# A change to a kernel

A Trainium2 kernel in Tile for eight cores. Each change is traced through the code before it is run; then its result is given, and at the end why.

## The inputs

From the reference program:

~~~python
D_MODEL = 2048
BATCH = 1
SEQ = 256
DEPTH = 2
PLE_DIM = 256
D_A = D_MODEL // 2
A_GROUPS = 8
CONV_A_WIDTH = 31
D_B = D_MODEL // 2
RG_HEADS = 8
RG_HEAD_DIM = D_B // RG_HEADS
CONV_B_WIDTH = 4
RG_C = 8.0
SB_HEADS = 16
SB_HEAD_DIM = D_MODEL // SB_HEADS
BLOCK_Q = 128
D_FF = 4 * D_MODEL
N_EVEN = (DEPTH + 1) // 2
N_ODD = DEPTH // 2
EPS = 1e-6
D_IN_REC = 2 * D_A + 2 * D_B
kernel_name = "hybrid_conformer_rglru_stickbreaking_trunk"
_drawn_inputs = setup_float32
def setup_float32(seed: int = 0) -> dict:
    key = jax.random.key(0)
    ks = jax.random.split(key, 32)
    f32 = jnp.float32
    nrm = lambda k, shape, fan_in: jax.random.normal(k, shape, f32) * (fan_in ** -0.5)
    gain = lambda k, shape: 1.0 + 0.05 * jax.random.normal(k, shape, f32)
    small = lambda k, shape: 0.02 * jax.random.normal(k, shape, f32)
    a_c = jax.random.uniform(ks[16], (N_EVEN, D_B), f32, 0.9, 0.999)
    a0 = a_c ** (1.0 / RG_C)
    rg_lambda = jnp.log(a0) - jnp.log1p(-a0)
    return {
        "x": jax.random.normal(ks[0], (BATCH, SEQ, D_MODEL), f32),
        "p": jax.random.normal(ks[1], (DEPTH, BATCH, SEQ, PLE_DIM), f32),
        "norm_mix_g": gain(ks[2], (DEPTH, D_MODEL)),
        "norm_mlp_g": gain(ks[3], (DEPTH, D_MODEL)),
        "norm_ple_g": gain(ks[4], (DEPTH, D_MODEL)),
        "norm_f_g": gain(ks[5], (D_MODEL,)),
        "w_in_rec": nrm(ks[6], (N_EVEN, D_MODEL, D_IN_REC), D_MODEL),
        "conv_a_w": nrm(ks[7], (N_EVEN, CONV_A_WIDTH, D_A), CONV_A_WIDTH),
        "conv_a_b": small(ks[8], (N_EVEN, D_A)),
        "ln_a_g": gain(ks[9], (N_EVEN, D_A)),
        "ln_a_b": small(ks[10], (N_EVEN, D_A)),
        "conv_b_w": nrm(ks[11], (N_EVEN, CONV_B_WIDTH, D_B), CONV_B_WIDTH),
        "conv_b_b": small(ks[12], (N_EVEN, D_B)),
        "w_rg_a": nrm(ks[13], (N_EVEN, RG_HEADS, RG_HEAD_DIM, RG_HEAD_DIM), RG_HEAD_DIM),
        "b_rg_a": small(ks[14], (N_EVEN, D_B)),
        "w_rg_x": nrm(ks[15], (N_EVEN, RG_HEADS, RG_HEAD_DIM, RG_HEAD_DIM), RG_HEAD_DIM),
        "b_rg_x": small(ks[17], (N_EVEN, D_B)),
        "rg_lambda": rg_lambda,
        "w_out_rec": nrm(ks[18], (N_EVEN, D_A + D_B, D_MODEL), D_A + D_B),
        "w_qkv": nrm(ks[19], (N_ODD, D_MODEL, 3 * D_MODEL), D_MODEL),
        "w_o_attn": nrm(ks[20], (N_ODD, D_MODEL, D_MODEL), D_MODEL),
        "w_mlp_up": nrm(ks[21], (DEPTH, D_MODEL, D_FF), D_MODEL),
        "w_mlp_down": nrm(ks[22], (DEPTH, D_FF, D_MODEL), D_FF),
        "w_ple_proj": nrm(ks[23], (DEPTH, PLE_DIM, D_MODEL), PLE_DIM),
        "w_ple_gate": nrm(ks[24], (DEPTH, D_MODEL, D_MODEL), D_MODEL),
    }
def setup_float32(seed=0):
    import zlib
    import numpy as np
    out = dict(_drawn_inputs(seed))
    spreads = {}
    factors = {'norm_ple_g': 7.326, 'conv_a_b': 3.157, 'ln_a_b': 6.832, 'b_rg_a': 52.824, 'b_rg_x': 29.04}
    for name, (base, spread) in spreads.items():
        noise = np.random.default_rng([zlib.crc32(name.encode()), seed]).standard_normal(out[name].shape)
        drawn = base * np.exp(spread * noise) if base else spread * noise
        out[name] = __import__('jax').numpy.asarray(drawn.astype(out[name].dtype))
    for name, factor in factors.items():
        out[name] = (out[name] * factor).astype(out[name].dtype)
    return out
def setup_inputs():
    return {k: jnp.asarray(v).astype(jnp.bfloat16) for k, v in setup_float32(0).items()}
~~~

## The kernel

This version passes the check below.

~~~python
from concourse import mybir
import concourse.bass as bass
from concourse import masks
ACT = mybir.ActivationFunctionType
ALU = mybir.AluOpType
AX = mybir.AxisListType
BF = mybir.dt.bfloat16
F32 = mybir.dt.float32
C8 = ("core_a", "core_b", "hbm")
G8 = [list(range(8))]
EPS = 1e-6
def input_shard_spec():
    return {
        "x": (None, None, "core_a"),
        "norm_mix_g": (None, "core_a"),
        "w_in_rec": (None, "core_a", ("core_b", "hbm")),
        "norm_mlp_g": (None, C8),
        "norm_ple_g": (None, C8),
        "norm_f_g": (C8,),
        "conv_a_w": (None, None, C8),
        "conv_a_b": (None, C8),
        "ln_a_g": (None, C8),
        "ln_a_b": (None, C8),
        "conv_b_w": (None, None, C8),
        "conv_b_b": (None, C8),
        "w_rg_a": (None, C8, None, None),
        "b_rg_a": (None, C8),
        "w_rg_x": (None, C8, None, None),
        "b_rg_x": (None, C8),
        "rg_lambda": (None, C8),
        "w_out_rec": (None, None, C8),
        "w_o_attn": (None, None, C8),
        "w_mlp_up": (None, None, C8),
        "w_ple_proj": (None, None, C8),
        "w_ple_gate": (None, None, C8),
    }
class K:
    def __init__(self, tc, ins, outs, pools, cc):
        self.tc, self.nc, self.ins, self.outs = tc, tc.nc, ins, outs
        self.p, self.pmm, self.ptp, self.psm, self.pacc = pools
        self.cc = cc
        self.wq = []
        self.gate = None
        self.stream = []
        self.semi = 0
    def t(self, shape, dt, name, tag=None):
        return self.p.tile(shape, dt, name=name, tag=tag or name)
    def ps(self, name, dt=F32, pool=None):
        pool = pool or self.pmm
        n = 512 if dt == F32 else 1024
        return pool.tile([128, n], dt, name=name, tag=pool.name)
    def mm(self, out, lhsT, rhs, first=True, last=True):
        return self.nc.tensor.matmul(out, lhsT=lhsT, rhs=rhs, start=first, stop=last)
    def after(self, d, prev):
        self.tc.add_manual_dep(
            d.ins, prev.ins.name,
            mybir.DependencyInfo(mybir.DependencyClass.Sync, mybir.DependencyReason.DATA),
            reason="weight stream order")
    def wload(self, out, in_, inflight=4):
        d = self.nc.sync.dma_start(out=out, in_=in_)
        if self.gate is not None:
            self.after(d, self.gate)
        if len(self.wq) >= inflight:
            self.after(d, self.wq[-inflight])
        self.wq.append(d)
        return d
    def add(self, name, tag, shape, src, store, pieces=4):
        st = {}
        kk = shape[1] // pieces
        for i in range(pieces):
            def go(i=i):
                if i == 0:
                    st["w"] = self.t(shape, BF, name, tag=tag) if tag is None or isinstance(tag, str) else tag
                    store.append(st["w"])
                a, b = i * kk, (i + 1) * kk
                self.wload(st["w"][:, a:b], src(a, b) if callable(src) else src[:, a:b])
            self.stream.append(go)
    def extra(self, fn):
        self.stream.append(fn)
    def pump(self, n):
        for _ in range(min(n, len(self.stream))):
            self.stream.pop(0)()
    def wload2(self, out, in_, n=4):
        kk = out.shape[1] // n
        for i in range(n):
            self.wload(out[:, i * kk:(i + 1) * kk], in_[:, i * kk:(i + 1) * kk])
    def sem(self):
        s = self.cc.sems[self.semi]
        self.semi += 1
        return s
    def gather(self, dst, src):
        s = self.sem()
        inc = self.cc.remote_dma_broadcast_einops(dst, src, remote_sem=s, repeat="R p f -> S p R f")
        self.cc.wait_inc(s, inc, acquire=[dst])
    def a2a(self, dst, src):
        s = self.sem()
        inc = self.cc.remote_dma_broadcast_einops(dst, src, remote_sem=s, rearrange="R p S f -> S p R f")
        self.cc.wait_inc(s, inc, acquire=[dst])
def kernel(tc, ins, outs):
    nc = tc.nc
    with (
        tc.sbuf_pool(name="sb", bufs=1) as p,
        tc.tile_pool(name="mm", bufs=4, space=bass.MemoryType.PSUM) as pmm,
        tc.tile_pool(name="tp", bufs=1, space=bass.MemoryType.PSUM) as ptp,
        tc.tile_pool(name="sm", bufs=1, space=bass.MemoryType.PSUM) as psm,
        tc.tile_pool(name="acc", bufs=2, space=bass.MemoryType.PSUM) as pacc,
    ):
        def mk(shape, dt, name):
            return p.tile(shape, dt, name=name, tag=name)
        XA = [mk([128, 8, 256], BF, f"xa{h}") for h in range(2)]
        XB = [mk([128, 8, 256], BF, f"xb{h}") for h in range(2)]
        RS = [mk([128, 8, 256], BF, f"rs{h}") for h in range(2)]
        BW = mk([128, 16, 256], BF, "bw")
        WQ = [mk([128, 16, 256], BF, f"wq{i}") for i in range(2)]
        P0 = mk([128, 8, 256], BF, "p0")
        XST = mk([128, 8, 2], F32, "xst")
        LNS = [mk([128, 8, 2], F32, f"lns{h}") for h in range(2)]
        ST = {(n, h): mk([128, 8, 1], F32, f"st{n}{h}") for n in ("h1", "h2", "h3", "h4", "h5", "h6") for h in range(2)}
        shared = [t[:] for t in XA + XB + RS + LNS + WQ + [BW, P0, XST]] + [t[:] for t in ST.values()]
        with tc.collective(replica_groups=G8, shared_outs=shared, sems=44) as cc:
            with tc.manual_schedule():
                body(K(tc, ins, outs, (p, pmm, ptp, psm, pacc), cc), XA, XB, RS, LNS, ST, BW, WQ, P0, XST)
def body(k, XA, XB, RS, LNS, ST, BW, WQ, P0, XST):
    nc, tc, ins = k.nc, k.tc, k.ins
    V, A, P, T = nc.vector, nc.scalar, nc.gpsimd, nc.tensor
    H2 = range(2)
    x = ins["x"]
    xn = k.t([128, 2, 1024], BF, "xn", tag="wqkv2")
    lam = k.t([128, 1], BF, "lam")
    prow0 = k.t([8, 128], BF, "prow0")
    prowA = k.t([35, 128], BF, "prowA")
    k.wload(xn[:, 0, :], x[0, 0:128, :])
    A.dma_start(out=lam[:], in_=ins["rg_lambda"].rearrange("o n -> n o"))
    A.dma_start(out=prow0[:], in_=ins["norm_mix_g"][0, :].rearrange("(r n) -> r n", n=128))
    A.dma_start(out=prowA[0:31, :], in_=ins["conv_a_w"][0])
    k.wload(xn[:, 1, :], x[0, 128:256, :])
    A.dma_start(out=prowA[31:35, :], in_=ins["conv_b_w"][0])
    identb = k.t([128, 128], BF, "identb")
    identf = k.t([128, 128], F32, "identf")
    onesb = k.t([128, 1], BF, "onesb")
    onesc = k.t([128, 1], F32, "onesc")
    onesm = k.t([128, 256], F32, "onesm")
    lneps = k.t([128, 2], F32, "lneps")
    mlow = k.t([128, 128], F32, "mlow")
    mupp = k.t([128, 128], F32, "mupp")
    masks.make_identity(nc, identb[:])
    wcount = [0]
    def warmup(n):
        wcount[0] += 1
        warm = k.ps(f"warm{wcount[0]}", F32, k.psm)
        for _ in range(n):
            k.mm(warm[:, 0:128], identb[:], identb[:])
    warmup(10)
    V.tensor_copy(identf[:], identb[:])
    V.memset(onesb[:], 1.0)
    V.memset(onesc[:], 1.0)
    V.memset(onesm[:], 1.0)
    V.memset(lneps[:, 0:1], 0.0)
    V.memset(lneps[:, 1:2], EPS / 8)
    neghalf = k.t([128, 1], F32, "neghalf")
    negone = k.t([128, 1], F32, "negone")
    V.memset(neghalf[:], -0.5)
    V.memset(negone[:], -1.0)
    yaP = k.t([128, 30 + 256], BF, "yaP")
    xrP = k.t([128, 4 + 256], BF, "xrP")
    V.memset(yaP[:, 0:30], 0.0)
    V.memset(xrP[:, 0:4], 0.0)
    winv = ins["w_in_rec"][0].rearrange("(k q) n -> q k n", q=128)
    win = [k.t([128, 4, 1024], BF, f"win{i}", tag=f"up{i + 2}") for i in H2]
    for kk in range(8):
        k.wload(win[kk // 4][:, kk % 4, :], winv[:, kk, :])
    prowB = k.t([6, 128], BF, "prowB")
    prowG = k.t([10, 128], BF, "prowG")
    xo = k.t([128, 2, 256], BF, "xo")
    pn = k.t([128, 2, 2, 256], BF, "pn", tag="jk")
    wpj = [k.t([128, 2, 256], BF, f"wpj{l}") for l in range(2)]
    wrg = k.t([128, 2, 128], BF, "wrg")
    gfb = k.t([128, 256], BF, "gfb")
    for i, nme in enumerate(["conv_a_b", "ln_a_g", "ln_a_b", "conv_b_b", "b_rg_a", "b_rg_x"]):
        P.dma_start(out=prowB[i:i + 1, :], in_=ins[nme][:, :])
    P.dma_start(out=wrg[:, 0, :], in_=ins["w_rg_a"][0, 0])
    P.dma_start(out=wrg[:, 1, :], in_=ins["w_rg_x"][0, 0])
    def wcol(src, name, store, tag=None):
        k.add(name, tag, [128, 16, 256], src.rearrange("(k q) n -> q k n", q=128), store)
    wout, up, dn, wg, wqkv, wo = [], ([], []), ([], []), [], [], []
    wcol(ins["w_out_rec"][0], "wout", wout, tag=BW)
    k.pump(3)
    pid = nc.sync.partition_id()
    own = (pid % 4) * 256
    def wup(l, store):
        for j in range(4):
            k.add(f"up{l}_{j}", f"up{j}", [128, 16, 256], ins["w_mlp_up"][l].rearrange("(k q) n -> q k n", q=128)[:, :, j * 256:(j + 1) * 256], store)
    def wdown0(store):
        v = ins["w_mlp_down"][0].rearrange("(k q) n -> q k n", q=128)
        for j in range(4):
            k.add(f"dn0_{j}", f"dn{j}", [128, 8, 512], lambda a, b, j=j: v[:, bass.ds(pid * 8 + a, b - a), j * 512:(j + 1) * 512], store)
    def wdown1(store):
        v = ins["w_mlp_down"][1].rearrange("(R u q) n -> q R u n", R=8, q=128)
        for j in range(4):
            k.add(f"dn1_{j}", f"dn{j}", [128, 16, 256], lambda a, b, j=j: v[:, a % 8:a % 8 + b - a, 2 * j + a // 8, bass.ds(pid * 256, 256)], store)
    k.extra(lambda: nc.sync.dma_start(out=prowG[8:10, :], in_=ins["norm_mix_g"][1, bass.ds(own, 256)].rearrange("(c n) -> c n", n=128)))
    k.extra(lambda: nc.sync.dma_start(out=xo[:], in_=x[0, :, bass.ds(own, 256)].rearrange("(h t) n -> t h n", t=128)))
    wup(0, up[0])
    wdown0(dn[0])
    wcol(ins["w_ple_gate"][0], "wg0", wg)
    for l in range(2):
        k.extra(lambda l=l: k.wload(pn[:, l], ins["p"][l, 0].rearrange("(h t) n -> t h n", t=128)))
        k.extra(lambda l=l: k.wload(wpj[l][:], ins["w_ple_proj"][l].rearrange("(k q) n -> q k n", q=128)))
    qkvv = ins["w_qkv"][0].rearrange("(k q) (g n) -> q k g n", q=128, g=3)
    for g in range(3):
        k.add(f"wqkv{g}", WQ[g] if g < 2 else None, [128, 16, 256], qkvv[:, :, g, bass.ds(pid * 256, 256)], wqkv)
    wcol(ins["w_o_attn"][0], "wo", wo)
    wup(1, up[1])
    wdown1(dn[1])
    wcol(ins["w_ple_gate"][1], "wg1", wg, tag=BW)
    c8 = k.t([128, 2], F32, "c8")
    xs = k.t([128, 4], F32, "xs")
    xsp = k.t([128, 2], F32, "xsp")
    rx = k.t([128, 2], F32, "rx")
    junk = k.t([128, 512], BF, "junk", tag="part0")
    junk2 = k.t([128, 512], BF, "junk2", tag="part1")
    A.activation(c8[:, 0:1], lam[:], ACT.Softplus, scale=-1.0)
    def xsq(h):
        A.activation(junk[:, 0:512], xn[:, h, 0:512], ACT.Square, scale=8192 ** -0.5, accum_out=xs[:, 2 * h:2 * h + 1])
    def xstat(h):
        V.scalar_tensor_tensor(junk2[:], xn[:, h, 512:1024], 1.0 / 8192, xn[:, h, 512:1024], op0=ALU.mult, op1=ALU.mult, accum_out=xs[:, 2 * h + 1:2 * h + 2])
    for h in H2:
        xstat(h)
    groups = [(V, 0, 4), (A, 4, 4)]
    pxt = [k.ps(f"pxt{b}", BF, k.pacc) for b in H2]
    def xtrans(h):
        for b, (_, k0, n) in enumerate(groups):
            for i in range(n):
                kk = k0 + i
                T.transpose(pxt[b][:, i * 256 + h * 128:i * 256 + h * 128 + 128], xn[:, h, kk * 128:(kk + 1) * 128], identb[:])
    g0 = k.t([128, 8], F32, "g0")
    parAb = k.t([128, 35], BF, "parAb")
    pt = k.ps("pt0", BF, k.ptp)
    xtrans(0)
    T.transpose(pt[:, 0:8], prow0[:], identb[0:8, 0:8])
    xtrans(1)
    V.tensor_copy(g0[:], pt[:, 0:8])
    dga = k.t([128, 31, 128], BF, "dga", tag="wo")
    dgb = k.t([128, 4, 128], BF, "dgb")
    dgt = k.t([128, 2], BF, "dgt")
    def diags(dst, a, n):
        P.affine_select(out=dst, in_=parAb[:, a:a + n].unsqueeze(2).to_broadcast([128, n, 128]), compare_op=ALU.is_equal, fill=0.0, base=0, pattern=[[0, n], [-1, 128]], channel_multiplier=1)
    xT = k.t([128, 8, 256], BF, "xT", tag="wg0")
    for i in range(4):
        for b, (e, k0, n) in enumerate(groups):
            kk = k0 + i
            src = pxt[b][:, i * 256:(i + 1) * 256]
            if e is V:
                V.tensor_scalar(xT[:, kk, :], src, g0[:, kk:kk + 1], None, op0=ALU.mult)
            else:
                A.activation(xT[:, kk, :], src, ACT.Copy, scale=g0[:, kk:kk + 1])
    xsq(0)
    xsq(1)
    V.tensor_scalar(c8[:, 1:2], c8[:, 0:1], -4.0, None, op0=ALU.mult)
    V.tensor_scalar(c8[:, 0:1], c8[:, 0:1], 4.0, None, op0=ALU.mult)
    A.activation(dgt[:, 1:2], lam[:], ACT.Exp, scale=0.0)
    def bcast(val, name, n=1, pool=None):
        pb = k.ps("pb_" + name, F32, pool or k.psm)
        for i in range(n):
            k.mm(pb[:, i * 128:(i + 1) * 128], val[:, i:i + 1].to_broadcast([128, 128]), identf[:])
        return pb
    pu = [[k.ps(f"pu{h}{c}") for c in range(2)] for h in H2]
    upay = k.t([128, 2, 8, 128], BF, "upay", tag="dn3")
    UR = [RS[h][:].rearrange("p r n -> p (r n)")[:, 0:1024].rearrange("p (r n) -> p r n", r=8) for h in H2]
    def umm(h, kk):
        for c in range(2):
            k.mm(pu[h][c][:], xT[:, kk, h * 128:(h + 1) * 128], win[kk // 4][:, kk % 4, c * 512:(c + 1) * 512], kk == 0, kk == 7)
    def usend(h):
        A.activation(upay[:, h, 4:8, :].rearrange("p s n -> p (s n)"), pu[h][1][:], ACT.Copy, scale=rx[:, h:h + 1])
        k.gate = V.tensor_scalar(upay[:, h, 0:4, :].rearrange("p s n -> p (s n)"), pu[h][0][:], rx[:, h:h + 1], None, op0=ALU.mult)
        s = k.sem()
        inc = k.cc.remote_dma_broadcast_einops(UR[h], upay[:, h], remote_sem=s, rearrange="R p S f -> S p R f")
        k.cc.wait_inc(s, inc, acquire=[UR[h]])
    for h, kk in ((0, 0), (1, 0), (0, 1), (1, 1)):
        umm(h, kk)
    pt2 = k.ps("pt2", BF, k.psm)
    T.transpose(pt2[:, 0:35], prowA[:], identb[0:35, 0:35])
    V.tensor_copy(parAb[:], pt2[:, 0:35])
    for h in H2:
        V.scalar_tensor_tensor(xsp[:, h:h + 1], xs[:, 2 * h:2 * h + 1], EPS / 8, xs[:, 2 * h + 1:2 * h + 2], op0=ALU.add, op1=ALU.add)
    k.gather(XST[:], xsp[:])
    diags(dgb[:], 31, 4)
    diags(dga[:, 0:16], 0, 16)
    V.tensor_reduce(xs[:, 0:2], XST[:].rearrange("p r s -> p s r"), op=ALU.add, axis=AX.X)
    P.tensor_tensor(rx[:], xs[:, 0:2], neghalf[:].to_broadcast([128, 2]), op=ALU.pow)
    diags(dga[:, 16:31], 16, 15)
    for h, kk in ((0, 2), (1, 2), (0, 3), (0, 4), (1, 3), (0, 5), (0, 6), (0, 7)):
        umm(h, kk)
    usend(0)
    k.pump(3)
    parB = k.t([128, 6], F32, "parB")
    parG = k.t([128, 10], F32, "parG")
    parH = k.t([128, 6], F32, "parH")
    pt = k.ps("pt1", BF, k.ptp)
    T.transpose(pt[:, 0:6], prowB[:], identb[0:6, 0:6])
    V.tensor_copy(parB[:], pt[:, 0:6])
    V.tensor_scalar(parH[:], parB[:], 0.5, None, op0=ALU.mult)
    for kk in range(4, 7):
        umm(1, kk)
    def pc(i):
        return parB[:, i:i + 1] if i < 6 else parG[:, i - 6:i - 5]
    ya = [k.t([128, 128], F32, f"ya{h}") for h in H2]
    yq = [k.t([128, 128], BF, f"yq{h}") for h in H2]
    lnp = [k.t([128, 2], F32, f"lnp{h}") for h in H2]
    buf = {n: k.t([128, 256], F32, n, tag=t) for n, t in (("sg", "as0"), ("xcf", "ap0"), ("sA", "am1"), ("sB", "gk1"), ("th", "gk0"), ("gq", "gt1"), ("gr", "gt0"), ("hs", "ap1"), ("rg1", "as1"))}
    rg0 = k.t([128, 256], F32, "rg0", tag="part0")
    xcb = k.t([128, 256], BF, "xcb")
    hc = [slice(0, 128), slice(128, 256)]
    def B(n, h):
        return buf[n][:, hc[h]]
    pra, prr, pcb, pca, pgt = {}, {}, {}, {}, {}
    def recv(h):
        prr[h] = k.ps(f"prr{h}", F32, k.pacc)
        pra[h] = k.ps(f"pra{h}", F32, k.pacc)
        def turned(dst, g):
            for i in range(2):
                k.mm(dst, UR[h][:, g + 4 * i, :], identb[:], i == 0, i == 1)
        turned(prr[h][:, 0:128], 2)
        V.tensor_copy(xrP[:, 4 + h * 128:132 + h * 128], prr[h][:, hc[0]])
        pga = k.ps(f"pga{h}", F32, k.psm)
        turned(pga[:, 0:128], 1)
        A.activation(B("sg", h), pga[:, 0:128], ACT.Tanh, scale=0.5)
        turned(pra[h][:, 0:128], 0)
        turned(pra[h][:, 256:384], 3)
    def gated(h):
        V.scalar_tensor_tensor(yaP[:, 30 + h * 128:158 + h * 128], B("sg", h), 1.0, pra[h][:, 0:128], op0=ALU.add, op1=ALU.mult)
    def conv_b(h):
        pcb[h] = k.ps(f"pcb{h}")
        for i in range(4):
            k.mm(pcb[h][:, 0:128], dgb[:, i, :], xrP[:, h * 128 + i + 1:h * 128 + i + 129], i == 0, i == 3)
        V.tensor_scalar(xcb[:, hc[h]], pcb[h][:, 0:128], pc(3), None, op0=ALU.add)
        A.copy(B("gr", h), pra[h][:, 256:384])
        A.activation(B("xcf", h), pcb[h][:, 0:128], ACT.Identity, scale=0.5, bias=parH[:, 3:4])
    def conv_a(h, a, b):
        if a == 0:
            pca[h] = k.ps(f"pca{h}")
        for i in range(a, b):
            k.mm(pca[h][:, 0:128], dga[:, i, :], yaP[:, h * 128 + i:h * 128 + i + 128], i == 0, i == 30)
    def gates(h, part=None, ps=None):
        if part != 1:
            ps = k.ps(f"pgt{h}")
            for j in range(2):
                k.mm(ps[:, hc[j]], wrg[:, j, :], xcb[:, hc[h]])
        if part == 0:
            return ps
        A.activation(rg0[:, hc[h]], ps[:, hc[0]], ACT.Tanh, scale=0.5, bias=parH[:, 4:5])
        A.activation(B("sA", h), rg0[:, hc[h]], ACT.Exp, scale=c8[:, 1:2], bias=c8[:, 1:2])
        A.activation(B("th", h), rg0[:, hc[h]], ACT.Tanh, scale=c8[:, 0:1], bias=c8[:, 0:1])
        A.activation(B("rg1", h), ps[:, hc[1]], ACT.Tanh, scale=0.5, bias=parH[:, 5:6])
    def gelu_a(h):
        V.scalar_tensor_tensor(B("gq", h), B("gr", h), 0.044715, B("gr", h), op0=ALU.mult, op1=ALU.mult)
        V.scalar_tensor_tensor(B("gq", h), B("gq", h), 1.0, B("gr", h), op0=ALU.add, op1=ALU.mult)
    def gelu_p(h):
        P.tensor_tensor(B("gq", h), B("gr", h), B("gr", h), op=ALU.mult)
        P.tensor_scalar(B("gq", h), B("gq", h), 0.044715, 1.0, op0=ALU.mult, op1=ALU.add)
        P.tensor_tensor(B("gq", h), B("gq", h), B("gr", h), op=ALU.mult)
    def gelu_t(h):
        A.activation(B("gq", h), B("gq", h), ACT.Tanh, scale=0.7978845608028654)
    def lru(h, i):
        if i == 1:
            V.scalar_tensor_tensor(B("xcf", h), B("rg1", h), 1.0, B("xcf", h), op0=ALU.add, op1=ALU.mult)
            return
        V.tensor_tensor(B("sB", h), B("sA", h), B("sA", h), op=ALU.mult)
        V.scalar_tensor_tensor(B("th", h), B("sB", h), 1.0, B("th", h), op0=ALU.add, op1=ALU.mult)
    def root(h):
        A.activation(dgt[:, 1:2], lam[:], ACT.Sqrt, scale=0.0)
        A.activation(B("th", h), B("th", h), ACT.Sqrt)
        A.activation(dgt[:, 0:1], lam[:], ACT.Exp, scale=0.0)
    def scan(h):
        V.tensor_tensor(B("xcf", h), B("xcf", h), B("th", h), op=ALU.mult)
        V.tensor_tensor_scan(B("hs", h), B("sA", h), B("xcf", h), buf["hs"][:, 127:128] if h else 0.0, op0=ALU.mult, op1=ALU.add)
    ypay = [k.t([128, 2, 128], BF, f"ypay{h}", tag=f"pay{h}") for h in H2]
    def ymul(h):
        V.scalar_tensor_tensor(B("gr", h), B("gq", h), 1.0, B("gr", h), op0=ALU.add, op1=ALU.mult)
        V.scalar_tensor_tensor(ypay[h][:, 1, :], B("gr", h), 0.5, B("hs", h), op0=ALU.mult, op1=ALU.mult)
    def conv_ev(h):
        V.tensor_scalar(ya[h][:], pca[h][:, 0:128], 0.5, pc(0), op0=ALU.mult, op1=ALU.add)
        V.tensor_tensor(yq[h][:], ya[h][:], ya[h][:], op=ALU.mult)
    def ln_send(h):
        pl = k.ps(f"pls{h}")
        k.mm(pl[:, 0:1], ya[h][:], onesc[:])
        k.mm(pl[:, 1:2], yq[h][:], onesb[:])
        k.gate = V.scalar_tensor_tensor(lnp[h][:], pl[:, 0:2], 1.0 / 1024, lneps[:], op0=ALU.mult, op1=ALU.add)
        k.gather(LNS[h][:], lnp[h][:])
    s_ = [k.t([128, 2], F32, f"lnr{h}") for h in H2]
    q_ = [k.t([128, 1], F32, f"lnq{h}") for h in H2]
    m_ = [k.t([128, 1], F32, f"lnm{h}") for h in H2]
    z_ = [k.t([128, 128], F32, f"lnz{h}") for h in H2]
    pln = {}
    lnv = [k.t([128, 128], F32, f"lnv{h}", tag=f"hT{h}b") for h in H2]
    def ln_col(h, i, val, pool):
        pln[h, i] = k.ps(f"pln{h}{i}", F32, pool)
        k.mm(pln[h, i][:, 0:128], val.to_broadcast([128, 128]), identf[:])
    def ln_a(h):
        V.tensor_reduce(s_[h][:], LNS[h][:].rearrange("p r s -> p s r"), op=ALU.add, axis=AX.X)
        V.scalar_tensor_tensor(m_[h][:], s_[h][:, 0:1], s_[h][:, 0:1], s_[h][:, 1:2], op0=ALU.mult, op1=ALU.subtract)
        V.tensor_scalar(m_[h][:], m_[h][:], -1.0, EPS, op0=ALU.mult, op1=ALU.max)
        P.tensor_tensor(q_[h][:], m_[h][:], neghalf[:], op=ALU.pow)
        ln_col(h, 0, s_[h][:, 0:1], k.ptp)
    def ln_b(h):
        ln_col(h, 1, q_[h][:, 0:1], k.psm)
    def ln_z(h):
        z = z_[h]
        V.tensor_tensor(z[:], z[:], pln[h, 1][:, 0:128], op=ALU.mult)
        A.activation(B("sg", h), z[:], ACT.Tanh, bias=parH[:, 2:3], scale=parH[:, 1:2])
    def ln_c(h):
        V.tensor_tensor(z_[h][:], ya[h][:], pln[h, 0][:, 0:128], op=ALU.subtract)
    def ln_o(h):
        z, v = z_[h], lnv[h]
        V.tensor_scalar(v[:], z[:], parH[:, 1:2], parH[:, 2:3], op0=ALU.mult, op1=ALU.add)
        k.gate = V.scalar_tensor_tensor(ypay[h][:, 0, :], B("sg", h), 1.0, v[:], op0=ALU.add, op1=ALU.mult)
    def ysend(h):
        k.gather(XA[h][:], ypay[h][:].rearrange("p c t -> p (c t)"))
    umm(1, 7)
    usend(1)
    k.pump(4)
    recv(0)
    gated(0)
    P.dma_start(out=prowG[0:4, :], in_=ins["norm_mlp_g"].rearrange("l (c n) -> (l c) n", n=128))
    P.dma_start(out=prowG[4:8, :], in_=ins["norm_ple_g"].rearrange("l (c n) -> (l c) n", n=128))
    masks.make_lower_triangular(nc, mlow[:], 1.0, diag=False)
    conv_b(0)
    conv_a(0, 0, 10)
    gates(0)
    conv_a(0, 10, 24)
    gelu_a(0)
    gelu_t(0)
    recv(1)
    lru(0, 0)
    conv_a(0, 24, 31)
    conv_ev(0)
    gated(1)
    root(0)
    ln_send(0)
    lru(0, 1)
    conv_b(1)
    k.pump(4)
    conv_a(1, 0, 8)
    ps_g = gates(1, 0)
    scan(0)
    conv_a(1, 8, 22)
    ln_a(0)
    ymul(0)
    ln_c(0)
    gates(1, 1, ps_g)
    gelu_p(1)
    conv_a(1, 22, 31)
    ln_b(0)
    conv_ev(1)
    ln_z(0)
    ln_send(1)
    hT = [k.t([128, 2, 128], F32, f"hT0_{h}", tag=f"hT{h}a") for h in H2]
    pto = k.ps("pto", BF, k.pacc)
    for h in H2:
        for c in range(2):
            T.transpose(pto[:, h * 256 + c * 128:h * 256 + (c + 1) * 128], xo[:, h, c * 128:(c + 1) * 128], identb[:])
    pt = k.ps("pt3", BF, k.pacc)
    T.transpose(pt[:, 0:10], prowG[:], identb[0:10, 0:10])
    ln_o(0)
    ysend(0)
    k.pump(2)
    warmup(16)
    lru(1, 0)
    root(1)
    ln_a(1)
    lru(1, 1)
    ln_c(1)
    V.tensor_copy(parG[:], pt[:, 0:10])
    scan(1)
    V.tensor_copy(hT[0][:].rearrange("p c t -> p (c t)"), pto[:, 0:256])
    gelu_t(1)
    ln_b(1)
    ln_z(1)
    ymul(1)
    ln_o(1)
    ysend(1)
    V.tensor_copy(hT[1][:].rearrange("p c t -> p (c t)"), pto[:, 256:512])
    V.tensor_scalar(mupp[:], mlow[:], -1.0, 1.0, op0=ALU.mult, op1=ALU.add)
    pT = [k.t([128, 2, 256], BF, f"pT{l}") for l in range(2)]
    projT = k.t([128, 2, 256], F32, "projT")
    projK = k.t([128, 2, 256], F32, "projK")
    projG = k.t([128, 2, 256], F32, "projG")
    def p_trans(l):
        pt = k.ps(f"ptp{l}", BF, k.ptp)
        for c in range(2):
            for h in H2:
                T.transpose(pt[:, c * 256 + h * 128:c * 256 + h * 128 + 128], pn[:, l, h, c * 128:(c + 1) * 128], identb[:])
        V.tensor_copy(pT[l][:].rearrange("p c t -> p (c t)"), pt[:, 0:512])
    def p_proj(l):
        ps = k.ps(f"pj{l}")
        for j in range(2):
            for kk in range(2):
                if l == 0:
                    k.mm(ps[:, j * 256:(j + 1) * 256], wpj[0][:, kk, j * 128:(j + 1) * 128], pT[0][:, kk, :], kk == 0, kk == 1)
                else:
                    k.mm(ps[:, j * 256:(j + 1) * 256], pT[1][:, kk, j * 128:(j + 1) * 128], wpj[1][:, kk, :], kk == 0, kk == 1)
        A.copy((projT, projK)[l][:].rearrange("p c t -> p (c t)"), ps[:, 0:512])
    def p_gain():
        for h in H2:
            V.tensor_tensor(projG[:, h, :], projK[:, h, :], gfb[:], op=ALU.mult)
    GM = {"h1": 6, "h2": 10, "h3": 14, "h4": 8, "h5": 12}
    def scaled(h, nm):
        hg = k.t([128, 2, 128], F32, f"hg{nm}{h}", tag=f"hg{h}")
        for c in range(2):
            A.activation(hg[:, c, :], hT[h][:, c, :], ACT.Copy, scale=pc(GM[nm] + c))
        return hg
    def send_c(h, nm, c, delta, dst, hg, st):
        if c == 0:
            st["pay"] = k.t([128, 2, 128], BF, f"pay{nm}{h}", tag=f"pay{h}")
            st["new"] = k.t([128, 2, 128], F32, f"hT{nm}{h}", tag=f"hT{h}" + ("b" if nm in ("h1", "h3", "h5") else "a"))
            st["sq"] = k.t([128, 2, 128], BF, f"sq{nm}{h}", tag=f"sq{h}")
        pay, new, sq = st["pay"], st["new"], st["sq"]
        d = V.scalar_tensor_tensor(pay[:, c, :], delta, pc(GM[nm] + c), hg[:, c, :], op0=ALU.mult, op1=ALU.add)
        if c == 0:
            k.gate = d
        else:
            k.gather(dst[:], pay[:].rearrange("p c t -> p (c t)"))
        V.tensor_tensor(new[:, c, :], delta, hT[h][:, c, :], op=ALU.add)
        d = A.activation(sq[:, c, :], new[:, c, :], ACT.Square)
        if c == 1:
            hT[h] = new
            sqs[h] = sq, d
    def send(h, nm, delta, dst, hg):
        st = {}
        for c in range(2):
            send_c(h, nm, c, delta[c], dst, hg, st)
    sqs = [None, None]
    def stats(h, nm):
        sq, k.gate = sqs[h]
        pl = k.ps(f"pst{nm}{h}", F32, k.psm)
        for c in range(2):
            k.mm(pl[:, 0:1], sq[:, c, :], onesb[:], c == 0, c == 1)
        sp = k.t([128, 1], F32, f"sp{nm}{h}", tag=f"sp{h}")
        V.tensor_scalar(sp[:], pl[:, 0:1], 1.0 / 2048, EPS / 8, op0=ALU.mult, op1=ALU.add)
        k.gather(ST[nm, h][:], sp[:])
    hls = {}
    def tokpow(h, nm, e, name):
        m = k.t([128, 1], F32, f"ms{nm}{h}", tag=f"ms{h}")
        V.tensor_reduce(m[:], ST[nm, h][:].rearrange("p r s -> p (r s)"), op=ALU.add, axis=AX.X)
        r = k.t([128, 1], F32, f"{name}{nm}{h}", tag=f"{name}{h}")
        P.tensor_tensor(r[:], m[:], (neghalf if e == -0.5 else negone)[:], op=ALU.pow)
        hl = k.t([128, 2], BF, f"{name}hl{nm}{h}", tag=f"{name}hl{h}")
        P.tensor_copy(hl[:, 0:1], r[:])
        P.tensor_tensor(hl[:, 1:2], r[:], hl[:, 0:1], op=ALU.subtract)
        hls[h, nm] = hl
        return r
    def rstd_of(h, nm):
        return tokpow(h, nm, -0.5, "rstd")
    def bc_sb(val, h, nm):
        pb = k.ps("pb_" + nm + str(h), F32, k.psm)
        for i in range(2):
            k.mm(pb[:, 0:128], hls[h, nm][:, i:i + 1].to_broadcast([128, 128]), identb[:], i == 0, i == 1)
        b = k.t([128, 128], F32, f"bc{nm}{h}", tag=f"bc{h}")
        A.copy(b[:], pb[:, 0:128])
        return b
    def bc3(b, n):
        return b[:].unsqueeze(1).to_broadcast([128, n, 128])
    def colmm(h, w, X, name, mid=None):
        ps = [k.ps(f"{name}{c}") for c in range(2)]
        for c in range(2):
            for kk in range(16):
                k.mm(ps[c][:, 0:128], w[:, kk, c * 128:(c + 1) * 128], X(kk), kk == 0, kk == 15)
                if mid and c == 1 and kk == 7:
                    mid()
        return [q[:, 0:128] for q in ps]
    def xk(buf, h):
        return lambda kk: buf[h][:, kk // 2, (kk % 2) * 128:(kk % 2) * 128 + 128]
    def xy(buf, h):
        return lambda kk: buf[h][:, kk % 8, (kk // 8) * 128:(kk // 8) * 128 + 128]
    hid = {}
    def upu(l, h, u, mid=None):
        X = xk(XB, h)
        if (l, h) not in hid:
            hid[l, h] = k.t([128, 8, 128], BF, f"hid{l}{h}", tag=f"hid{h}")
        j, m = divmod(u, 2)
        ps = k.ps(f"pup{l}{h}{u}")
        for kk in range(16):
            k.mm(ps[:, 0:128], up[l][j][:, kk, m * 128:(m + 1) * 128], X(kk), kk == 0, kk == 15)
            if kk == 7 and mid:
                mid()
        r = k.t([128, 128], F32, f"rel{l}{h}{u}", tag=f"rel{u % 2}")
        A.activation(r[:], ps[:, 0:128], ACT.Relu)
        V.tensor_tensor(hid[l, h][:, u, :], r[:], r[:], op=ALU.mult)
    part = {}
    evac = {}
    prev = {}
    def dnu(l, h, u, mid=None):
        if (l, h) not in part:
            part[l, h] = P0[:].rearrange("p r n -> p (r n)").rearrange("p (m t) -> p m t", m=16) if h == 0 else k.t([128, 16, 128], BF, f"part{l}{h}", tag=f"part{h}")
        j, o = u // 2, (u % 2) * 2
        w = lambda m, kk: dn[l][j][:, kk, (o + m) * 128:(o + m + 1) * 128]
        if u == 0:
            pss = [k.ps(f"pdn{l}{h}{u}{m}") for m in range(2)]
            for m, kk in [(0, i) for i in range(7)] + [(1, i) for i in range(7)] + [(0, 7), (1, 7)]:
                k.mm(pss[m][:, 0:128], w(m, kk), hid[l, h][:, kk, :], kk == 0, kk == 7)
            for m in range(2):
                V.tensor_tensor(part[l, h][:, m, :], pss[m][:, 0:128], inv[h][:], op=ALU.mult)
            return
        ps = k.ps(f"pdn{l}{h}{u}")
        for m in range(2):
            for kk in range(8):
                k.mm(ps[:, m * 128:(m + 1) * 128], w(m, kk), hid[l, h][:, kk, :], kk == 0, kk == 7)
            if m == 0 and mid:
                mid()
        prev[l, h] = evac.get((l, h))
        evac[l, h] = V.tensor_tensor(part[l, h][:, 2 * u:2 * u + 2, :], ps[:, 0:256].rearrange("p (m t) -> p m t", m=2), bc3(inv[h], 2), op=ALU.mult)
    HG = [[BW[:, 0:8, :], BW[:, 8:16, :], RS[0][:, :, :], P0[:, :, :]],
          [WQ[i][:, c * 8:(c + 1) * 8, :] for i in range(2) for c in range(2)]]
    acc = {}
    def hsend(h, j):
        k.gather(HG[h][j], hid[1, h][:, 2 * j:2 * j + 2, :].rearrange("p u t -> p (u t)"))
    def dcol(h, j, c):
        if (h, c) not in acc:
            acc[h, c] = k.ps(f"pD{h}{c}", F32, k.pacc)
        for i in range(16):
            R, u = i % 8, i // 8
            k.mm(acc[h, c][:, 0:128], dn[1][j][:, i, c * 128:(c + 1) * 128], HG[h][j][:, R, u * 128:(u + 1) * 128], j == 0 and i == 0, j == 3 and i == 15)
        if j == 3:
            t = k.t([128, 128], F32, f"dl{h}{c}", tag=f"lnz{c}")
            V.tensor_tensor(t[:], acc[h, c][:, 0:128], inv[h][:], op=ALU.mult)
            if c == 0:
                acc[h] = {}
            send_c(h, "h5", c, t[:], XA[h], hg5[h], acc[h])
    hg5 = {}
    def rs_send(l, h):
        k.gate = prev[l, h]
        k.a2a(RS[h][:], part[l, h][:, :, :].rearrange("p (r c) t -> p r (c t)", r=8))
    def rs_sum(l, h):
        ps = [k.ps(f"prs{l}{h}{c}") for c in range(2)]
        for c in range(2):
            for r in range(8):
                k.mm(ps[c][:, 0:128], identb[:], RS[h][:, r, c * 128:(c + 1) * 128], r == 0, r == 7)
        return [q[:, 0:128] for q in ps]
    vals = {}
    def prep(h, nm, e=-0.5):
        vals[h, nm] = tokpow(h, nm, e, "rstd" if e == -0.5 else "inv")
    def stage_B(h):
        hg = scaled(h, "h1")
        ps = colmm(h, wout[0], xy(XA, h), f"pB{h}")
        send(h, "h1", ps, XB[h], hg)
    inv = {}
    def invb(h, nm):
        inv[h] = bc_sb(vals[h, nm], h, nm)
    def after_mlp(l, h, nm):
        hg = scaled(h, nm)
        ps = rs_sum(l, h)
        send(h, nm, ps, XA[h], hg)
    rbs = {}
    def rb(h, nm):
        r = vals[h, nm]
        rbs[h, nm] = (r, bc_sb(r, h, nm))
    def stage_gate0(h):
        hg = scaled(h, "h3")
        prep(h, "h2")
        ps = colmm(h, wg[0], xk(XA, h), f"pE{h}", mid=lambda: rb(h, "h2"))
        t = k.t([128, 2, 128], F32, f"gt{h}")
        b = rbs[h, "h2"][1]
        for c in range(2):
            V.tensor_tensor(t[:, c, :], ps[c], b[:], op=ALU.mult)
            A.activation(t[:, c, :], t[:, c, :], ACT.Sigmoid)
        for c in range(2):
            V.tensor_tensor(t[:, c, :], t[:, c, :], projT[:, c, h * 128:(h + 1) * 128], op=ALU.mult)
        send(h, "h3", [t[:, 0, :], t[:, 1, :]], XB[h], hg)
    qT = [k.t([128, 2, 128], BF, f"qT{h}") for h in H2]
    kT = k.t([128, 2, 256], BF, "kT")
    vv = [k.t([128, 256], BF, f"vv{h}") for h in H2]
    def stage_q(h):
        prep(h, "h3")
        psq = colmm(h, wqkv[0], xk(XB, h), f"pq{h}")
        rb(h, "h3")
        for c in range(2):
            V.tensor_tensor(qT[h][:, c, :], psq[c], rbs[h, "h3"][1][:], op=ALU.mult)
    def stage_k(h):
        psk = colmm(h, wqkv[1], xk(XB, h), f"pk{h}")
        for c in range(2):
            V.tensor_tensor(kT[:, c, h * 128:(h + 1) * 128], psk[c], rbs[h, "h3"][1][:], op=ALU.mult)
    pvs = {}
    def stage_v(h, a, b):
        X = xk(XB, h)
        if a == 0:
            pvs[h] = k.ps(f"pv{h}")
        for kk in range(a, b):
            k.mm(pvs[h][:, 0:256], X(kk), wqkv[2][:, kk, :], kk == 0, kk == 15)
        if b == 16:
            A.activation(vv[h][:], pvs[h][:, 0:256], ACT.Copy, scale=rbs[h, "h3"][0][:])
    att = {}
    def attn_scores(h):
        nk = (h + 1) * 128
        ps = k.ps(f"pz{h}")
        for c in range(2):
            k.mm(ps[:, c * nk:(c + 1) * nk], qT[h][:, c, :], kT[:, c, 0:nk])
        s = k.t([128, 2, nk], F32, f"as{h}")
        m = k.t([128, 2, nk], F32, f"am{h}")
        sc = 1.0 / 128 ** 0.5
        z = ps[:, 0:2 * nk]
        A.activation(m[:].rearrange("p c n -> p (c n)"), z, ACT.Sigmoid, scale=-sc)
        A.activation(s[:].rearrange("p c n -> p (c n)"), z, ACT.Sigmoid, scale=sc)
        d = slice(nk - 128, nk)
        V.tensor_tensor(m[:, :, d], m[:, :, d], bc3(mupp, 2), op=ALU.max)
        V.tensor_tensor(s[:, :, d], s[:, :, d], bc3(mlow, 2), op=ALU.mult)
        pr = k.t([128, 2, nk], F32, f"ap{h}")
        V.memset(pr[:, :, nk - 1:nk], 1.0)
        for c in range(2):
            V.tensor_tensor_scan(pr[:, c, 0:nk - 1][:, ::-1], m[:, c, 1:nk][:, ::-1], onesm[:, 0:nk - 1], 1.0, op0=ALU.mult, op1=ALU.mult)
        w = k.t([128, 2, nk], BF, f"aw{h}")
        V.tensor_tensor(w[:], s[:], pr[:], op=ALU.mult)
        att[h] = w
    def attn_wt(h):
        w = att[h]
        nb = h + 1
        pt = k.ps(f"pwt{h}", BF, k.ptp)
        for c in range(2):
            for b in range(nb):
                o = (c * nb + b) * 128
                T.transpose(pt[:, o:o + 128], w[:, c, b * 128:(b + 1) * 128], identb[:])
        wT = k.t([128, 2 * nb, 128], BF, f"wT{h}")
        k.gate = A.copy(wT[:].rearrange("p b t -> p (b t)"), pt[:, 0:2 * nb * 128])
        att[h] = wT
    def attn_out(h):
        wT = att[h]
        nb = h + 1
        po = k.ps(f"po{h}")
        for c in range(2):
            for b in range(nb):
                k.mm(po[:, c * 128:(c + 1) * 128], vv[b][:, c * 128:(c + 1) * 128], wT[:, c * nb + b, :], b == 0, b == nb - 1)
        pay = k.t([128, 2, 128], BF, f"opay{h}", tag=f"pay{h}")
        V.tensor_copy(pay[:].rearrange("p c t -> p (c t)"), po[:, 0:256])
        k.gather(XA[h][:], pay[:].rearrange("p c t -> p (c t)"))
    def stage_wo(h):
        hg = scaled(h, "h4")
        ps = colmm(h, wo[0], xk(XA, h), f"pH{h}")
        send(h, "h4", ps, XB[h], hg)
    h5 = [None, None]
    h5g = [None, None]
    def turn(h):
        pt = k.ps(f"ph5{h}", F32, k.ptp)
        for c in range(2):
            T.transpose(pt[:, c * 128:(c + 1) * 128], hT[h][:, c, :], identf[:])
        h5[h] = k.t([128, 256], F32, f"h5{h}")
        A.copy(h5[h][:], pt[:, 0:256])
        h5g[h] = k.t([128, 256], F32, f"h5g{h}")
        V.tensor_tensor(h5g[h][:], h5[h][:], gfb[:], op=ALU.mult)
    def stage_gate1(h):
        X = xk(XA, h)
        s = k.t([128, 256], F32, f"gk{h}")
        u = k.t([128, 256], F32, f"as{h}_k", tag=f"as{h}")
        pay = k.t([128, 256], BF, f"fpay{h}", tag=f"pay{h}")
        sp = k.t([128, 3], F32, f"sp6{h}")
        jk = k.t([128, 256], BF, f"jk{h}", tag="jk")
        prep(h, "h5")
        r = vals[h, "h5"]
        def tail(c):
            cs = slice(c * 128, (c + 1) * 128)
            V.tensor_tensor(s[:, cs], s[:, cs], projK[:, h, cs], op=ALU.mult)
            V.tensor_tensor(s[:, cs], s[:, cs], h5[h][:, cs], op=ALU.add)
        for c in range(2):
            cs = slice(c * 128, (c + 1) * 128)
            ps = k.ps(f"pK{h}{c}")
            for kk in range(16):
                k.mm(ps[:, 0:128], X(kk), wg[1][:, kk, cs], kk == 0, kk == 15)
            A.activation(s[:, cs], ps[:, 0:128], ACT.Sigmoid, scale=r[:])
            V.tensor_tensor(u[:, cs], s[:, cs], projG[:, h, cs], op=ALU.mult)
            V.tensor_tensor(pay[:, cs], u[:, cs], h5g[h][:, cs], op=ALU.add)
            if c == 0:
                tail(0)
        k.gather(XB[h][:], pay[:])
        tail(1)
        return h, s, sp, jk
    def gate1_stats(h, s, sp, jk):
        for c in range(2):
            cs = slice(c * 128, (c + 1) * 128)
            A.activation(jk[:, cs], s[:, cs], ACT.Square, scale=2048 ** -0.5, accum_out=sp[:, c:c + 1])
        V.scalar_tensor_tensor(sp[:, 2:3], sp[:, 0:1], EPS / 8, sp[:, 1:2], op0=ALU.add, op1=ALU.add)
        k.gather(ST["h6", h][:], sp[:, 2:3])
    def finish(h):
        r = rstd_of(h, "h6")
        o = P0[:].rearrange("p r n -> p (r n)") if h == 0 else k.t([128, 2048], BF, f"o{h}", tag=f"part{h}")
        for c in range(4):
            cs = slice(c * 512, (c + 1) * 512)
            V.tensor_scalar(o[:, cs], XB[h][:, c * 2:(c + 1) * 2, :].rearrange("p r n -> p (r n)"), r[:], None, op0=ALU.mult)
            (A if c % 2 else nc.sync).dma_start(out=k.outs[0][0, h * 128:(h + 1) * 128, cs], in_=o[:, cs])
    def U(l, h, *us, mid=None):
        for i, u in enumerate(us):
            upu(l, h, u, mid if i == len(us) - 1 else None)
    def D(l, h, *us, mid=None):
        for i, u in enumerate(us):
            dnu(l, h, u, mid if i == len(us) - 1 else None)
    def st(h, nm):
        return lambda: stats(h, nm)
    stage_B(0)
    k.pump(2)
    warmup(12)
    stage_B(1)
    k.pump(27)
    A.activation(dgt[:, 1:2], lam[:], ACT.Sigmoid)
    U(0, 0, 0, mid=st(0, "h1"))
    U(0, 0, 1, 2, mid=st(1, "h1"))
    U(0, 0, 3)
    prep(0, "h1", -1.0)
    U(0, 0, 4)
    prep(1, "h1", -1.0)
    U(0, 0, 5)
    invb(0, "h1")
    U(0, 0, 6)
    invb(1, "h1")
    U(0, 0, 7)
    D(0, 0, 0, 1)
    U(0, 1, 0)
    D(0, 0, 2, 3)
    U(0, 1, 1)
    D(0, 0, 4, 5)
    U(0, 1, 2)
    D(0, 0, 6, 7)
    rs_send(0, 0)
    P.dma_start(out=gfb[:], in_=ins["norm_f_g"].rearrange("(o n) -> o n", o=1).to_broadcast([128, 256]))
    k.pump(4)
    U(0, 1, 3, 4, 5)
    after_mlp(0, 0, "h2")
    p_trans(0)
    U(0, 1, 6, 7, mid=st(0, "h2"))
    k.pump(8)
    p_proj(0)
    D(0, 1, 0)
    stage_gate0(0)
    D(0, 1, 1, 2)
    stats(0, "h3")
    k.pump(12)
    D(0, 1, 3)
    stage_q(0)
    stage_k(0)
    stage_v(0, 0, 4)
    attn_scores(0)
    stage_v(0, 4, 16)
    D(0, 1, 4)
    attn_wt(0)
    D(0, 1, 5)
    attn_out(0)
    k.pump(1)
    D(0, 1, 6, 7)
    rs_send(0, 1)
    k.pump(1)
    p_trans(1)
    warmup(6)
    p_proj(1)
    stage_wo(0)
    after_mlp(0, 1, "h2")
    warmup(8)
    stats(0, "h4")
    warmup(8)
    stats(1, "h2")
    k.pump(7)
    U(1, 0, 0, 1)
    hsend(0, 0)
    stage_gate0(1)
    prep(0, "h4", -1.0)
    U(1, 0, 2, 3)
    stats(1, "h3")
    hsend(0, 1)
    k.pump(10)
    U(1, 0, 4)
    p_gain()
    stage_q(1)
    stage_k(1)
    stage_v(1, 0, 4)
    attn_scores(1)
    stage_v(1, 4, 16)
    U(1, 0, 5)
    hsend(0, 2)
    U(1, 0, 6)
    attn_wt(1)
    U(1, 0, 7)
    attn_out(1)
    hsend(0, 3)
    k.pump(2)
    dcol(0, 0, 0)
    dcol(0, 0, 1)
    dcol(0, 1, 0)
    stage_wo(1)
    dcol(0, 1, 1)
    dcol(0, 2, 0)
    stats(1, "h4")
    k.pump(100)
    dcol(0, 2, 1)
    invb(0, "h4")
    hg5[0] = scaled(0, "h5")
    U(1, 1, 0, 1)
    hsend(1, 0)
    U(1, 1, 2, 3)
    hsend(1, 1)
    prep(1, "h4", -1.0)
    dcol(0, 3, 0)
    dcol(0, 3, 1)
    U(1, 1, 4, 5)
    hsend(1, 2)
    stats(0, "h5")
    turn(0)
    invb(1, "h4")
    U(1, 1, 6, 7)
    hsend(1, 3)
    g1 = stage_gate1(0)
    hg5[1] = scaled(1, "h5")
    dcol(1, 0, 0)
    gate1_stats(*g1)
    dcol(1, 0, 1)
    dcol(1, 1, 0)
    dcol(1, 1, 1)
    finish(0)
    dcol(1, 2, 0)
    dcol(1, 2, 1)
    dcol(1, 3, 0)
    dcol(1, 3, 1)
    warmup(10)
    stats(1, "h5")
    turn(1)
    warmup(14)
    g1 = stage_gate1(1)
    gate1_stats(*g1)
    finish(1)
~~~

## The check

Each version is built for the chip and then run in the instruction-level simulator with its race detector on. The run must end, and the outputs must be finite and agree with the reference within bounds. A version can fail by a data race, a semaphore race, a deadlock, NaN or inf, wrong values, a read of memory that it has not written, or a refusal by the build. The simulator fills memory that was never written with NaN and refuses most reads of bytes that still belong to an earlier tile. Tile gives a tile its slot at its first write; tiles of one tag take their slots in the order in which the code first writes them, while other ready work may be reordered; a deadlock over slots is found when the kernel is built. The race detector takes semaphore waits and drains, with what follows from them, as order. Queue order serves between TensorE's matmuls and transposes, except in the row-tile case below; on another engine it does not order a compute instruction's write after an earlier compute instruction's read, whatever the distance. It also counts as data races, when nothing orders them, two engines on one PSUM bank and 32-partition quadrant, reads included; two matmuls from different row tiles of one tiling mode into one bank and quadrant; and two Pool instructions in which different Q7 cores both read or both write the same 16 partitions, the cores being counted from each operand's start partition. A wait on an engine's compute instruction covers its earlier compute instructions. Most reads of SBUF or PSUM bytes last written under another tensor's name are refused, padding included.

## Change 1, to the kernel above

~~~diff
--- before.py
+++ after.py
@@ -729,7 +729,7 @@
             for b in range(nb):
                 k.mm(po[:, c * 128:(c + 1) * 128], vv[b][:, c * 128:(c + 1) * 128], wT[:, c * nb + b, :], b == 0, b == nb - 1)
         pay = k.t([128, 2, 128], BF, f"opay{h}", tag=f"pay{h}")
-        V.tensor_copy(pay[:].rearrange("p c t -> p (c t)"), po[:, 0:256])
+        k.gate = V.tensor_copy(pay[:].rearrange("p c t -> p (c t)"), po[:, 0:256])
         k.gather(XA[h][:], pay[:].rearrange("p c t -> p (c t)"))
     def stage_wo(h):
         hg = scaled(h, "h4")
@@ -823,7 +823,7 @@
     after_mlp(0, 0, "h2")
     p_trans(0)
     U(0, 1, 6, 7, mid=st(0, "h2"))
-    k.pump(8)
+    k.pump(6)
     p_proj(0)
     D(0, 1, 0)
     stage_gate0(0)
@@ -843,18 +843,17 @@
     k.pump(1)
     D(0, 1, 6, 7)
     rs_send(0, 1)
-    k.pump(1)
     p_trans(1)
     warmup(6)
+    stage_wo(0)
+    k.pump(1)
+    after_mlp(0, 1, "h2")
     p_proj(1)
-    stage_wo(0)
-    after_mlp(0, 1, "h2")
-    warmup(8)
     stats(0, "h4")
-    warmup(8)
-    stats(1, "h2")
-    k.pump(7)
-    U(1, 0, 0, 1)
+    warmup(12)
+    U(1, 0, 0, mid=st(1, "h2"))
+    k.pump(6)
+    U(1, 0, 1)
     hsend(0, 0)
     stage_gate0(1)
     prep(0, "h4", -1.0)
@@ -876,7 +875,7 @@
     U(1, 0, 7)
     attn_out(1)
     hsend(0, 3)
-    k.pump(2)
+    k.pump(5)
     dcol(0, 0, 0)
     dcol(0, 0, 1)
     dcol(0, 1, 0)
@@ -895,11 +894,12 @@
     prep(1, "h4", -1.0)
     dcol(0, 3, 0)
     dcol(0, 3, 1)
-    U(1, 1, 4, 5)
+    U(1, 1, 4)
+    invb(1, "h4")
+    U(1, 1, 5)
     hsend(1, 2)
     stats(0, "h5")
     turn(0)
-    invb(1, "h4")
     U(1, 1, 6, 7)
     hsend(1, 3)
     g1 = stage_gate1(0)
~~~

### Trace

1. The diff, in order.
 - attn_out: `k.gate` is now the VectorE copy out of `po` into `opay{h}` (tag pay{h}). This changes the manual dependencies of later weight DMAs.
 - `k.pump(8)` becomes 6: pieces of wqkv1 and wqkv2 move later.
 - After `rs_send(0, 1)`: one pump is dropped; `stage_wo(0)`, `k.pump(1)`, `after_mlp(0, 1)`, `p_proj(1)` is the new order (pools mm and sm; XB[0], XA[1], projK). Two warmups of 8 become one of 12 placed after stats(0,"h4"), `stats(1, "h2")` becomes the mid of `U(1, 0, 0)`, and `k.pump(7)` becomes 6 after that unit.
 - After `hsend(0, 3)`: pump 2 becomes 5.
 - `invb(1, "h4")` moves ahead of `U(1, 1, 5)` (pool sm, tag bc1).

2. Do all weights still arrive in code before their readers? The stream by index: wout 0-3, prowG 4, xo 5, up0 6-21, dn0 22-37, wg0 38-41, pn/wpj 42-45, wqkv0 46-49, wqkv1 50-53, wqkv2 54-57, wo 58-61, up1 62-77, dn1 78-93, wg1 94-97. The pumps up to `k.pump(4)` after gfb are 3+3+4+4+2+2+27+4 = 49, unchanged. Then:
 - old: 57, 69, 70, 71, 78, 88, 90, all
 - new: 55, 67, 68, 69, 75, 85, 90, all

 The totals meet again at 90.

3. First readers against the new counts.
 - `stage_gate0(0)` at 55 needs wg0 to 41, and p_proj(0) needs 43.
 - `stage_q(0)`, `stage_k(0)`, `stage_v(0, ...)` run at 67 and need up to 57.
 - `stage_wo(0)` at 68 needs `wo[0]`, pieces 58-61.
 - p_proj(1) needs wpj[1] at 45.
 - `U(1, 0, 0)` at 69 (pieces 0..68) uses only `up[1][0]`, pieces 62-65; unit 1 is also j=0.
 - `U(1, 0, 2, 3)` at 75 uses j=1, pieces 66-69.
 - `U(1, 0, 4)` at 85 uses j=2, pieces 70-73; units 6 and 7 use j=3, pieces 74-77.

 The tightest is j=0 before the 6-pump, and it holds, as piece 65 went out in the 12-pump.

4. The dcol readers: at 90, dn1_0 (78-81), dn1_1 (82-85) and dn1_2 (86-89) are complete. `dcol(0, 0, ...)`, `dcol(0, 1, ...)` and `dcol(0, 2, 0)` precede `k.pump(100)` and use j up to 2. Piece 89 is the last one needed and the pump of 5 delivers exactly 85..89. `dcol(0, 3, 0)` comes after the full pump. No unwritten read arises, and no store index runs past its list, since each list is appended at piece 0.

5. Could a tile's first write now fall before the old tenant's last read? Every count is at or behind the old one, so writes only move later in the stream. Against moved readers:
 - wqkv2 (slot of xn) first writes at piece 54, in the 6-pump.
 - wo replaces dga, whose reads ended with conv_a(1).
 - up1_1 first writes at 66 in the 12-pump, after `U(0, 1, 6, 7)`.
 - dn1_0 replaces dn0_0, read last by `D(0, 1, 1, 2)`; its first write is piece 78 in the 10-pump.
 - dn1_2 at 86 follows `D(0, 1, 5)`.

 All old reads are earlier in code. `wg1` goes into BW only in `k.pump(100)`, still after `dcol(0, 1, 1)`, the last reader of the gathered halves there.

6. Can the new gate close a cycle? `wload` does `self.after(d, self.gate)`, with the gate always an instruction already emitted. For half 0, `k.pump(1)` (piece 67) waits on the copy of `po`, which needs vv and wT, and so weights up to 57. For half 1, pieces 85-89 wait on the copy in `attn_out(1)`, which follows units needing only pieces up to 77. The new `k.pump(1)` after `stage_wo(0)` waits on the c=0 payload write of that stage, needing wo up to 61. The 6-pump waits on the Square in `sqs[1]` set by after_mlp(0,1), since stats(1,"h2") assigns `k.gate`. Every edge points backwards, and the `wq[-4]` edges do too, so an in-order queue of weight DMAs finds no loop.

7. Collective order. Gathers and all-to-alls draw `self.cc.sems[self.semi]` in code order. Old: attn_out XA[0], rs_send RS[1], stage_wo XB[0], after_mlp XA[1], stats h4 of half 0, stats h2 of half 1, hsend(0,0). The new order is identical, because the mid of `U(1, 0, 0)` still falls before `hsend(0, 0)`. No gather is added, so the number of semaphores drawn does not change, and all eight cores run the same list. Each semaphore is drawn once, so no second increment can meet its wait.

8. PSUM around the moved block. Pool mm has four slots: pH takes two, prs two, pj one, pup one, each evacuated within its stage. Does the mid break the open group of `pup100`? `stats(1, "h2")` writes `pst` in pool sm, another bank, between kk=7 and kk=8. The PSUM page of the Trainium skill limits a start's clearing to the bank of its output, so the partial sum keeps its bits. Pool sm has one slot: pst h4, the warmup of 12, pst h2, in that order; each pst is read by its `tensor_scalar` before the next tenant, and warm tiles have no reader.

9. Data of the moved stages. `stage_wo(0)` reads XA[0] from attn_out(0), and hT[0] was set to "h3" by `stage_gate0(0)`; `scaled` takes its own tag hg0. `after_mlp(0, 1, "h2")` reads RS[1], sent just before. `p_proj(1)` reads pT[1] from p_trans(1), placed earlier, and writes projK; p_gain comes later. `stats(1, "h2")` takes `sqs[1]` from after_mlp, which still precedes it. Tag sq1 gets its next tile only in `stage_gate0(1)`, later. `U(1, 0, 0)` reads XB[0], gathered in stage_wo(0), as before.

10. The moved `invb(1, "h4")`. Is its value there? `prep(1, "h4", -1.0)` stands before `dcol(0, 3, 0)`, so `vals` and `hls[1, "h4"]` exist. The matmuls of bc_sb use sm, then the copy frees it ahead of pst h5. Tag bc1 held the "h3" broadcast, last read in `stage_k(1)`; units `U(1, 1, 4)` and 5 do not read inv. Its readers, the c=0 and c=1 tails of `dcol(1, 3, ...)`, come later. No other bc1 tile lies between old and new place, so the value is the same.

11. New operands: none; the copy whose result is kept already existed, and gates were already taken from VectorE and from `A.copy`. No tile, tag or shape is added, so space is unchanged.

12. Weighing: the riskiest access is `U(1, 0, 0)` reading up1_0 before the delayed pump, with dcol(0,2,0) on dn1_2 next; the counts of 69 and 90 cover both. No fault was found in order, slots, gates or semaphores. What remains is the unprinted behaviour of the builder. The forecast is a pass.

Verdict before the run: it passes the check (chance of passing: 91 in 100).

### Result

The version passed the check.

## Why change 1 passed

A near version read memory that it had not written, or went out of bounds:

~~~text
concourse.bass_interp.WorkerFailure: Worker process crashed during simulation: 1 (exit code 1), 2 (exit code 1), 3 (exit code 1), 4 (exit code 1), 6 (exit code 1), 7 (exit code 1), 8 (exit code 1)
Worker 1 raised RuntimeError: Attempt to read data for sbuf tensor dn1_2_2231 (id: 235) accessed memory that's potentially conflicting with
- dn0_2_740 (line 47, id: 128)
~~~

From that version to this one:

~~~diff
--- before.py
+++ after.py
@@ -730,5 +730,5 @@
                 k.mm(po[:, c * 128:(c + 1) * 128], vv[b][:, c * 128:(c + 1) * 128], wT[:, c * nb + b, :], b == 0, b == nb - 1)
         pay = k.t([128, 2, 128], BF, f"opay{h}", tag=f"pay{h}")
-        V.tensor_copy(pay[:].rearrange("p c t -> p (c t)"), po[:, 0:256])
+        k.gate = V.tensor_copy(pay[:].rearrange("p c t -> p (c t)"), po[:, 0:256])
         k.gather(XA[h][:], pay[:].rearrange("p c t -> p (c t)"))
     def stage_wo(h):
@@ -861,5 +861,5 @@
     stats(1, "h3")
     hsend(0, 1)
-    k.pump(8)
+    k.pump(10)
     U(1, 0, 4)
     p_gain()
@@ -876,5 +876,5 @@
     attn_out(1)
     hsend(0, 3)
-    k.pump(4)
+    k.pump(5)
     dcol(0, 0, 0)
     dcol(0, 0, 1)
~~~

The easiest place to break is `dcol(0, 2, 0)`, which reads from all 16 slices, and so all four pieces, of `dn[1][2]` before `k.pump(100)`. Tile `dn1_2` is stream pieces 86 to 89. The pumps total 49 up to the one after the `gfb` load, then 55, 67, 68, 69, 75, 85 and, with `k.pump(5)`, 90. Pieces 0 to 89 are therefore issued, with none to spare.

The near version has `k.pump(8)` and `k.pump(4)` instead, so it stops at 87: only piece 86 of `dn1_2` is issued before the read. The bytes that pieces 87 to 89 would fill still belong to `dn0_2`, whose slot `dn1_2` takes under tag `dn2`. The message names that pair: a read of `dn1_2_2231` conflicts with `dn0_2_740`. The message gives no range, but piece 86 is issued before the read and Tile makes the read wait for it, so the conflicting bytes are those of the missing pieces. Either raise alone would reach 88 or 89, still short (not run). The deciding rule, that most reads of bytes that still belong to an earlier tile are refused, is the check's and the message shows such a refusal. The new gate on the `po` copy does not alter how many pieces are issued.

On a chip. No chip run of this version is shown, and a pass in the simulator leaves that open.

The trace in hindsight. The forecast was right. Step 4 decided it: the pump of 5 "delivers exactly 85..89", and a recount gives pieces 85 to 89 and a total of 90. Step 1 is false where it says that "pieces of wqkv1 and wqkv2 move later": the shorter pump still issues 49 to 54, so wqkv1 (50 to 53) stays and only pieces 55 and 56, both of wqkv2, move out of it. Step 12 is false where it says "the riskiest access is `U(1, 0, 0)`" and puts `dcol(0, 2, 0)` next: that unit needs pieces to 65 with 69 issued, three to spare, whereas `dcol(0, 2, 0)` needs 90 of 90. The counts in steps 2, 3 and 5 and the gates in step 6 recount as written. Step 12's doubt about "the unprinted behaviour of the builder" was a guess; the pass settles it for the build and simulator only.

To carry over. When a change redistributes a weight stream over pump calls, total the pieces at each reader and compare with the last piece of the tile it reads; the reader with no piece to spare is the one to check first.
